# A change to a kernel

A Trainium2 kernel in Tile. Each change is traced through the code before it is run; then its result is given, and at the end why.

## The inputs

From the reference program:

~~~python
D_MODEL = 1024
BATCH = 1
SEQ = 256
DEPTH = 2
CHUNK = 64
HEAD_DIM = 64
QBLOCK = 128
ROPE_THETA = 10000.0
EPS = 1e-6
NEG = -1e30
A_HEADS = 8
IDX_HEADS = 4
IDX_DIM = 64
IDX_TOPK_MAX = 256
B_HEADS = 8
B_PAST_CHUNKS = 8
B_REL_CLIP = 256
C_HEADS = 8
D_HEADS = 8
D_KV_HEADS = 2
D_GROUP = D_HEADS // D_KV_HEADS
D_WINDOW = 128
D_WINDOW_CHUNKS = -(-D_WINDOW // CHUNK)
D_FF = 2816
CONV_WIDTH = 3
N_EVEN = (DEPTH + 1) // 2
N_ODD = DEPTH // 2
EVEN_SPLITS = (A_HEADS * HEAD_DIM, A_HEADS * HEAD_DIM, A_HEADS * HEAD_DIM,
               IDX_HEADS * IDX_DIM, IDX_DIM, IDX_HEADS,
               B_HEADS * HEAD_DIM, B_HEADS * HEAD_DIM, B_HEADS * HEAD_DIM)
ODD_SPLITS = (C_HEADS * HEAD_DIM, C_HEADS * HEAD_DIM, C_HEADS * HEAD_DIM, C_HEADS,
              D_HEADS * HEAD_DIM, D_KV_HEADS * HEAD_DIM, D_KV_HEADS * HEAD_DIM)
EVEN_IN = sum(EVEN_SPLITS)
ODD_IN = sum(ODD_SPLITS)
EVEN_OUT = (A_HEADS + B_HEADS) * HEAD_DIM
DEPTH_2 = 1
CONV_CH = D_MODEL
CONV_K = 31
def setup_inputs(seed=0):
    out = dict(first_inputs(seed))
    for name, value in second_inputs(seed + 1).items():
        if name != "x":
            out[name + "_2"] = value
    return out
def setup_inputs(seed=0):
    import zlib
    import numpy as np
    out = dict(_drawn_inputs(seed))
    spreads = {}
    factors = {'sinks': 8.0,
     'conv_dw_b_2': 8.0,
     'conv_ln_g_2': 3.172,
     'conv_ln_b_2': 26.839,
     'delta_norm_g_2': 3.784,
     'g_pl_2': 23.722,
     'g_pl_proj_2': 9.739,
     'g_ffn_2': 2.715}
    for name, (base, spread) in spreads.items():
        noise = np.random.default_rng([zlib.crc32(name.encode()), seed]).standard_normal(out[name].shape)
        drawn = base * np.exp(spread * noise) if base else spread * noise
        out[name] = jnp.asarray(drawn.astype(out[name].dtype))
    for name, factor in factors.items():
        out[name] = (out[name] * factor).astype(out[name].dtype)
    return out
~~~

## The kernel

This version passes the check below. Parts that the changes do not touch are left out, as marked.

~~~python
from contextlib import ExitStack
import numpy as np
import concourse.bacc as _bacc
import concourse.bass as bass
import concourse.tile as tile
from concourse import mybir
from concourse._compat import with_exitstack
from concourse.bass_utils import run_bass_kernel_spmd
F32 = mybir.dt.float32
FR = mybir.dt.float32r
BF = mybir.dt.bfloat16
I32 = mybir.dt.int32
AF = mybir.ActivationFunctionType
OP = mybir.AluOpType
AX = mybir.AxisListType
PSUM = bass.MemoryType.PSUM
T = 256
D = 1024
DFF = 2816
NEG = -1e30
EPS = 1e-6
LN_EPS = 1e-5
GLU_AT = {0: (0,), 1: (1,), 2: (2,), 3: (3,)}
CONV_PE = {2: (0,), 3: (1,)}
NATIVE = ("q0", "k0", "v0", "b0", "a0", "v1", "v2", "v3")
XF, XE, XO, XL = 1, 0, 0, 1
def up_down(up, down):
    s = []
    for i in range(11):
        s += [(up, 0, 8, 256 * i, 256), (up, 0, 8, DFF + 256 * i, 256)]
    for i in range(4):
        s += [(down, k0, nk, 256 * i, 256) for k0, nk in ((0, 8), (8, 7), (15, 7))]
    return s
# ... lines 34 to 57 left out
def columns():
    off, o = {}, 0
    for n, w in (("g_mix0", 8), ("g_mix1", 8), ("g_ffn0", 8), ("g_ffn1", 8), ("g_out", 8), ("g_mix2", 8),
                 ("g_ffn2", 8), ("g_pl", 8), ("cw0", 132), ("cw1", 132), ("cb0", 44), ("cb1", 44),
                 ("dw", 248), ("dwb", 8), ("lng", 8), ("lnb", 8), ("qkvw", 120), ("dng", 1),
                 ("klg", 64), ("klb", 64), ("fb", 8), ("sink", 8), ("alog", 16), ("dtb", 16)):
        off[n] = (o, w)
        o += w
    return off, o
# ... lines 67 to 93 left out
        same = p[:, None] // (2 * b) == p[None, :] // (2 * b)
        low = same & ((p[:, None] // b) % 2 == 1) & ((p[None, :] // b) % 2 == 0)
        f = np.eye(128) - low
        g = np.eye(128) - low.T
        lev.append(np.concatenate([f, g], 1))
    c["lev"] = np.concatenate(lev, 1)
    return c
CONST_A = ("ident", "cos", "sin", "mcaus", "le", "ge", "lt", "gt", "mf", "mb")
NGAIN = 64
def const_layout():
    c = constants()
    off, o = {}, 0
    for n in CONST_A:
        off[n] = (o, c[n].shape[1])
        o += c[n].shape[1]
    return c, off, o
F16 = mybir.dt.float16
WSZ = 8 * 256
class Weights:
    def __init__(self, nc, flat, spec, raw, hi, lo):
        self.nc, self.flat, self.spec = nc, flat, spec
        self.rawp, self.hip, self.lop = raw, hi, lo
        self.i, self.off = 0, 0
        self.extra, self.turn = None, 0
    def more(self, pool, n):
        self.extra, self.turn = (pool, n), 0
    def rings(self):
        if self.extra is None:
            return self.hip, self.lop, {}
        self.turn += 1
        p, n = self.extra
        if (self.turn - 1) % (n + 2) < 2:
            return self.hip, self.lop, {}
        return p, p, {"bufs": n}
    def raw(self, name):
        n, k0, nk, c0, w = self.spec[self.i]
        assert n == name, (n, name)
        t = self.rawp.tile([128, WSZ], F32, tag="raw", name=f"raw{self.i}")
        self.nc.sync.dma_start(t[:, :nk * w], bass.AP(tensor=self.flat.tensor, offset=self.flat.offset + self.off,
                                                      ap=[[nk * w, 128], [1, nk * w]]))
        self.i += 1
        self.off += 128 * nk * w
        return t[:, :nk * w].rearrange("p (k c) -> p k c", k=nk)
    def split(self, name, parts=1):
        r = self.raw(name)
        nk, w = r.shape[1], r.shape[2]
        hp, lp, kw = self.rings()
        hi = hp.tile([128, WSZ], FR, tag="hi", name=f"hi{self.i}", **kw)[:, :nk * w]
        lo = lp.tile([128, WSZ], FR, tag="lo", name=f"lo{self.i}", **kw)[:, :nk * w]
        hi, lo = (t.rearrange("p (k c) -> p k c", k=nk) for t in (hi, lo))
        n = -(-nk // parts)
        for a in range(0, nk, n):
            b = min(nk, a + n)
            self.nc.scalar.copy(hi[:, a:b], r[:, a:b])
            self.nc.vector.tensor_tensor(lo[:, a:b], r[:, a:b], hi[:, a:b].bitcast(F32), OP.subtract)
        return hi, lo
@with_exitstack
def emit(ctx, tc, A):
    nc = tc.nc
    V, S, PE = nc.vector, nc.scalar, nc.tensor
    pool = lambda name, bufs, **k: ctx.enter_context(tc.tile_pool(name=name, bufs=bufs, **k))
    cp, sp = pool("cp", 1), pool("sp", 1)
    W = Weights(nc, A["wts"], weight_spec(), pool("raw", 2), pool("hi", 2), pool("lo", 2))
    banks = {}
    def phase(stack, name, tags):
        p = stack.enter_context(tc.tile_pool(name=name, bufs=1, space=PSUM))
        banks.clear()
        banks.update({t: (p, t, n) for t, n in tags.items()})
    def bank(tag, name):
        p, tag, n = banks[tag]
        return p.tile([128, 512], F32, tag=tag, name=name, bufs=n)
    poff, npar = columns()
    gain = cp.tile([128, NGAIN], F32, name="gain")
    nc.sync.dma_start(gain, A["gain"])
    h = cp.tile([128, 8, T], F32, name="h")
    for k in range(0, 8, 2):
        nc.sync.dma_start(h[:, k:k + 2], A["xT"][:, k:k + 2])
    hg = cp.tile([128, 8, T], F32, name="hg")
    xp = pool("xp", 1)
    new_xs = lambda: xp.tile([128, 8, 512], FR, tag="xs0", name="xs0")
    xs1 = cp.tile([128, 8, 512], FR, name="xs1")
    acc = cp.tile([128, T], F32, name="acc")
    ones = cp.tile([128, 128], F32, name="ones")
    V.memset(ones, 1.0)
    onesm = cp.tile([128, 128], F32, name="onesm")
    V.memset(onesm, 1.0 / D)
    _, coff, ncst = const_layout()
    cst = cp.tile([128, ncst], F32, name="cst")
    par = cp.tile([128, npar - NGAIN], F32, name="par")
    C = {n: cst[:, o:o + w] for n, (o, w) in coff.items()}
    Pm = {n: gain[:, o:o + w] if o < NGAIN else par[:, o - NGAIN:o - NGAIN + w] for n, (o, w) in poff.items()}
    ident = C["ident"]
    def mm(out, lhsT, rhs, start=True, stop=True):
        PE.matmul(out, lhsT=lhsT, rhs=rhs, start=start, stop=stop, skip_group_check=True)
    def transpose(out, in_):
        PE.transpose(out, in_, ident)
    def mmA(out, w, xs, m, k0=0, start=True, stop=True, ks=None):
        hi, lo = w
        ks = range(hi.shape[1]) if ks is None else ks
        for n, k in enumerate(ks):
            a, b, x = hi[:, k, 128 * m:128 * m + 128], lo[:, k, 128 * m:128 * m + 128], xs[:, k0 + k]
            mm(out, a, x[:, :T], start and n == 0, False)
            mm(out, a, x[:, T:], False, False)
            mm(out, b, x[:, :T], False, stop and n == len(ks) - 1)
    def mmN(out, raw, x, m):
        n = raw.shape[1]
        for k in range(n):
            mm(out, raw[:, k, 128 * m:128 * m + 128], x[:, k], k == 0, k == n - 1)
    def mmB(out, w, xs, j, c0=0, cn=None):
        hi, lo = w
        nk, cn = hi.shape[1], cn or hi.shape[2]
        for k in range(nk):
            xh, xl = xs[:, k, 128 * j:128 * j + 128], xs[:, k, T + 128 * j:T + 128 * j + 128]
            mm(out, xh, hi[:, k, c0:c0 + cn], k == 0, False)
            mm(out, xh, lo[:, k, c0:c0 + cn], False, False)
            mm(out, xl, hi[:, k, c0:c0 + cn], False, k == nk - 1)
    def split_into(xs_k, src, scale=None):
        if scale is None:
            S.copy(xs_k[:, :T], src)
            V.tensor_tensor(xs_k[:, T:], src, xs_k[:, :T].bitcast(F32), OP.subtract)
        else:
            S.activation(xs_k[:, :T], src, AF.Copy, scale=scale)
            V.scalar_tensor_tensor(xs_k[:, T:], src, scale, xs_k[:, :T].bitcast(F32), OP.mult, OP.subtract)
    def small(n, name, bufs=2):
        return sp.tile([128, n], F32, tag=name, name=name, bufs=bufs)
    def rsqrt(out, m, n):
        t, mh = small(32, "nw_t")[:, :n], small(32, "nw_m")[:, :n]
        V.tensor_scalar(t.bitcast(I32), m.bitcast(I32), 1, None, OP.logical_shift_right)
        V.tensor_scalar(out.bitcast(I32), t.bitcast(I32), -1, 0x5F3759DF, OP.mult, OP.add)
        V.tensor_scalar(mh, m, -0.5, None, OP.mult)
        for _ in range(3):
            V.tensor_tensor(t, out, out, OP.mult)
            V.tensor_tensor(t, t, mh, OP.mult)
            V.scalar_tensor_tensor(out, t, 1.5, out, OP.add, OP.mult)
    def square_acc(k, src, dst, **scale):
        q = dst if k == 0 else sp.tile([128, T], F32, tag="sq", name="sq", bufs=2)
        S.activation(q, src, AF.Square, **scale)
        if k:
            V.tensor_tensor(dst, dst, q, OP.add)
    def mean_cols(a):
        ps = bank("t", "mc")
        for j in range(2):
            mm(ps[:, j:j + 1], a[:, 128 * j:128 * j + 128], onesm[:, 0:1])
        return ps[:, :2]
    def row_bcast(col, name):
        dg = sp.tile([128, T], F32, tag="diag", name="diag", bufs=1)
        for j in range(2):
            V.tensor_scalar(dg[:, 128 * j:128 * j + 128], ident, col[:, j:j + 1], None, OP.mult)
        ps = bank("t", name)
        mm(ps[:, :T], ones, dg)
        return ps[:, :T]
    def rstd_cols(a, eps=EPS):
        m, r = small(2, "rm"), small(2, "rs", 3)
        V.tensor_scalar(m, mean_cols(a), eps, None, OP.add)
        rsqrt(r, m, 2)
        return r
    def rstd_row(r):
        t = sp.tile([128, T], F32, tag="rsb", name="rsb", bufs=2)
        S.copy(t, row_bcast(r, "rb"))
        return t
    def residual(k, ps):
        V.tensor_tensor(h[:, k], h[:, k], ps, OP.add)
        square_acc(k, h[:, k], acc)
    def scaled_xs(rb, keep=False):
        for k in range(8):
            t = hg[:, k] if keep else sp.tile([128, T], F32, tag="xh", name="xh", bufs=2)
            V.tensor_tensor(t, hg[:, k], rb, OP.mult)
            split_into(xs1[:, k], t)
    def pieces_A(name, xs, n, use, parts=1):
        for i in range(n):
            w = W.split(name, parts)
            ps = bank("mm", "mmA")
            for m in range(2):
                mmA(ps[:, T * m:T * m + T], w, xs, m)
            for m in range(2):
                use(2 * i + m, ps[:, T * m:T * m + T])
    def ffn(up, dn, g, conv, r):
        with ExitStack() as st:
            fp = st.enter_context(tc.tile_pool(name=up, bufs=1))
            if XF:
                W.more(fp, XF)
                st.callback(lambda: setattr(W, "extra", None))
            phase(st, up + "p", {"mm": 6, "t": 2})
            for k in range(8):
                S.activation(hg[:, k], h[:, k], AF.Copy, scale=g[:, k:k + 1])
            r = r() if callable(r) else r
            rb = rstd_row(r)
            hid = fp.tile([128, 22, 512], FR, tag="hid", name="hid")
            for i in range(11):
                src = []
                for _ in range(2):
                    ps = bank("mm", "mmU")
                    w = W.raw(up) if i == 0 else W.split(up)
                    for m in range(2):
                        if i == 0:
                            mmN(ps[:, T * m:T * m + T], w, hg, m)
                        else:
                            mmA(ps[:, T * m:T * m + T], w, xs1, m)
                    src.append(ps)
                if i == 0:
                    scaled_xs(rb)
                    for q in range(2):
                        t = fp.tile([128, 512], F32, tag="uns", name="uns", bufs=2)
                        for m in range(2):
                            V.tensor_tensor(t[:, T * m:T * m + T], src[q][:, T * m:T * m + T], rb, OP.mult)
                        src[q] = t
                if conv is not None:
                    cw, cb = conv
                    for q in range(2):
                        a = fp.tile([128, 512], F32, tag=f"cv{q}", name="cv", bufs=2)
                        for m in range(2):
                            ch = 22 * q + 2 * i + m
                            x, y = src[q][:, T * m:T * m + T], a[:, T * m:T * m + T]
                            S.activation(y, x, AF.Identity, bias=cb[:, ch:ch + 1], scale=cw[:, 3 * ch + 2:3 * ch + 3])
                            for d in (1, 2):
                                V.scalar_tensor_tensor(y[:, d:], x[:, :T - d], cw[:, 3 * ch + 2 - d:3 * ch + 3 - d],
                                                       y[:, d:], OP.mult, OP.add)
                        src[q] = a
                s = fp.tile([128, 512], F32, tag="sil", name="sil", bufs=2)
                S.activation(s, src[0], AF.Silu)
                V.tensor_tensor(s, s, src[1], OP.mult)
                s3 = s.rearrange("p (m t) -> p m t", m=2)
                hh = hid[:, 2 * i:2 * i + 2]
                S.copy(hh[:, :, :T], s3)
                V.tensor_tensor(hh[:, :, T:], s3, hh[:, :, :T].bitcast(F32), OP.subtract)
            for i in range(4):
                ps = bank("mm", "mmD")
                k0 = 0
                for a in range(3):
                    w = W.split(dn)
                    for m in range(2):
                        mmA(ps[:, T * m:T * m + T], w, hid, m, k0, a == 0 and m == 0, a == 2)
                    k0 += w[0].shape[1]
                for m in range(2):
                    residual(2 * i + m, ps[:, T * m:T * m + T])
    QB = ((0, 128), (128, 384))
    def attend(hd, qT, kT, v, logits, ap, y, sink):
        ps = bank("s", "at_s")
        mm(ps[:, 0:128], qT[:, 0:128], kT[:, 0:128])
        mm(ps[:, 128:384], qT[:, 128:256], kT)
        L = logits(hd, ps)
        nm = small(2, "at_nm", 3)
        for j, (a, b) in enumerate(QB):
            V.tensor_reduce(nm[:, j:j + 1], L[:, a:b], AX.X, OP.max, negate=True)
        if sink is not None:
            V.tensor_scalar(nm, nm, sink[1][:, hd:hd + 1], None, OP.min)
        pr = ap.tile([128, 384], F32, tag="at_p", name="at_p", bufs=3)
        sm = small(2, "at_sm", 3)
        for j, (a, b) in enumerate(QB):
            S.activation(pr[:, a:b], L[:, a:b], AF.Exp, bias=nm[:, j:j + 1], accum_out=sm[:, j:j + 1])
        if sink is not None:
            es = small(2, "at_es", 3)
            S.activation(es, nm, AF.Exp, bias=sink[0][:, hd:hd + 1])
            V.tensor_tensor(sm, sm, es, OP.add)
        V.reciprocal(sm, sm)
        for j, (a, b) in enumerate(QB):
            V.tensor_scalar(pr[:, a:b], pr[:, a:b], sm[:, j:j + 1], None, OP.mult)
        tp = bank("tr", "at_t")
        for b in range(3):
            transpose(tp[:, 128 * b:128 * b + 128], pr[:, 128 * b:128 * b + 128])
        pT = ap.tile([128, 384], F32, tag="at_pT", name="at_pT", bufs=3)
        S.copy(pT, tp[:, :384])
        mm(y, v(0), pT[:, 0:256], True, False)
        mm(y[:, 128:256], v(1), pT[:, 256:384], False, True)
    def attention(qT, kT, vN, logits, ap, ys, k0, kv=lambda hd: hd, sink=None):
        for p in range(4):
            yp = bank("y", "at_y")
            for hd in (2 * p, 2 * p + 1):
                o, c = 64 * (hd % 2), kv(hd)
                attend(hd, qT[o:o + 64, p], kT(hd, o), lambda kb: vN[:, kb, 64 * c:64 * c + 64], logits, ap,
                       yp[o:o + 64, :T], sink)
            split_into(ys[:, k0 + p], yp[:, :T])
    def out_proj(name, ys, first):
        ac = [bank("mm", "mmO") for _ in range(4)]
        dst = lambda m: ac[m // 2][:, T * (m % 2):T * (m % 2) + T]
        for c in range(2):
            w = W.split(name)
            for k in range(4):
                for m in range(4):
                    mmA(dst(4 * c + m), w, ys, m, first, k == 0 and m % 2 == 0, False, ks=[k])
        w = [W.split(name) for _ in range(2)]
        for k in range(2):
            for m in range(8):
                mmA(dst(m), w[m // 4], ys, m % 4, 4 - first, False, False, ks=[k])
        for m in range(8):
            mmA(dst(m), w[m // 4], ys, m % 4, 4 - first, False, True, ks=[2, 3])
            if m % 2:
                residual(m - 1, dst(m - 1))
                residual(m, dst(m))
    def rope(dst, src, nh, ap):
        n = nh * 64
        s4 = src.rearrange("p j (n e i) -> p j n e i", e=2, i=32)
        cs = C["cos"].rearrange("p (j i) -> p j i", j=2)
        sn = C["sin"].rearrange("p (j e i) -> p j e i", j=2, e=2)
        b = ap.tile([128, 2, 512], F32, tag="rope", name="rope", bufs=1)[:, :, :n]
        b4 = b.rearrange("p j (n e i) -> p j n e i", e=2, i=32)
        for j in range(2):
            for e in range(2):
                V.tensor_tensor(b4[:, j, :, e], s4[:, j, :, 1 - e], sn[:, j, e][:, None, :].to_broadcast([128, nh, 32]),
                                OP.mult)
            V.tensor_tensor(dst[:, j].rearrange("p (n i) -> p n i", i=64), src[:, j].rearrange("p (n i) -> p n i", i=64),
                            cs[:, j][:, None, :].to_broadcast([128, nh, 64]), OP.mult)
            V.tensor_tensor(dst[:, j], dst[:, j], b[:, j], OP.add)
    def to_feat(dst, src, n):
        for a in range(0, n, 2):
            ps = bank("s", "tf")
            w = min(2, n - a)
            for b in range(w):
                for j in range(2):
                    transpose(ps[:, T * b + 128 * j:T * b + 128 * j + 128], src[:, j, 128 * (a + b):128 * (a + b) + 128])
            S.copy(dst[:, a:a + w], ps[:, :T * w].rearrange("p (a t) -> p a t", a=w))
    def nat(name, xs, *parts):
        w = W.split(name)
        for j in range(2):
            ps = bank("mm", "mmB")
            mmB(ps[:, :w[0].shape[2]], w, xs, j)
            for d, dc, a, n, rr in parts:
                S.activation(d[:, j, dc:dc + n], ps[:, a:a + n], AF.Copy, scale=rr[:, j:j + 1])
    def mask_logits(m, ap):
        def f(hd, ps):
            t = ap.tile([128, 384], F32, tag="at_l", name="at_l", bufs=3)
            V.tensor_tensor(t, ps[:, :384], m, OP.add)
            return t
        return f
    def log1pexp(dst, x, n):
        e, d, q = small(n, "lp_e", 1), small(n, "lp_d", 1), small(n, "lp_q", 1)
        V.tensor_scalar(e, x, -1.0, None, OP.mult)
        V.tensor_tensor(e, e, x, OP.min)
        S.activation(e, e, AF.Exp)
        V.tensor_scalar(d, e, 2.0, None, OP.add)
        V.reciprocal(d, d)
        V.tensor_tensor(e, e, d, OP.mult)
        V.tensor_tensor(d, e, e, OP.mult)
        V.tensor_scalar(q, d, 2.0 / 17, 2.0 / 15, OP.mult, OP.add)
        for c in (13, 11, 9, 7, 5, 3, 1):
            V.tensor_tensor(q, q, d, OP.mult)
            V.tensor_scalar(q, q, 2.0 / c, None, OP.add)
        V.tensor_tensor(dst, q, e, OP.mult)
    ATT = {"mm": 4, "s": 2, "tr": 1, "y": 1}
    def att_phase(st, name):
        phase(st, name, ATT)
        banks["t"] = banks["s"]
    with ExitStack() as st:
        ap = st.enter_context(tc.tile_pool(name="ev", bufs=1))
        if XE:
            W.more(ap, XE)
            st.callback(lambda: setattr(W, "extra", None))
        att_phase(st, "evp")
        xs0 = new_xs()
        raw = W.raw("even_in")
        nc.sync.dma_start(cst, A["cst"])
        pk = [bank("mm", "mmK") for _ in range(2)]
        for k in range(8):
            V.tensor_scalar(hg[:, k], h[:, k], Pm["g_mix0"][:, k:k + 1], None, OP.mult)
            split_into(xs0[:, k], hg[:, k])
            square_acc(k, h[:, k], acc)
        for k in range(8):
            for j in range(2):
                mm(pk[j][:, :68], hg[:, k, 128 * j:128 * j + 128], raw[:, k], k == 0, k == 7)
        r = rstd_cols(acc)
        r8 = small(2, "r8")
        V.tensor_scalar(r8, r, 0.125, None, OP.mult)
        rb, rb8 = rstd_row(r), ap.tile([128, T], F32, name="rb8")
        V.tensor_scalar(rb8, rb, 0.125, None, OP.mult)
        ki = ap.tile([128, 2, 128], F32, name="ki")
        wi = ap.tile([128, 2, 4], F32, name="wi")
        for j in range(2):
            S.activation(ki[:, j, :64], pk[j][:, :64], AF.Copy, scale=r[:, j:j + 1])
            S.activation(wi[:, j], pk[j][:, 64:68], AF.Copy, scale=r[:, j:j + 1])
        qin = ap.tile([128, 2, 512], F32, tag="nat", name="qin", bufs=2)[:, :, :256]
        nat("even_in", xs0, (qin, 0, 0, 256, r))
        nc.sync.dma_start(par, A["par"])
        mu, var = small(2, "lnmu"), small(2, "lnv")
        V.tensor_reduce(mu, ki[:, :, :64], AX.X, OP.add)
        V.tensor_scalar(mu, mu, 1.0 / 64, None, OP.mult)
        kc = ap.tile([128, 2, 128], F32, name="kc")
        for j in range(2):
            V.tensor_scalar(kc[:, j, :64], ki[:, j, :64], mu[:, j:j + 1], None, OP.subtract)
            S.activation(kc[:, j, 64:], kc[:, j, :64], AF.Square, accum_out=var[:, j:j + 1])
        V.tensor_scalar(var, var, 1.0 / 64, EPS, OP.mult, OP.add)
        rk = small(2, "lnr")
        rsqrt(rk, var, 2)
        for j in range(2):
            V.scalar_tensor_tensor(ki[:, j, :64], kc[:, j, :64], rk[:, j:j + 1], Pm["klg"], OP.mult, OP.mult)
            V.tensor_tensor(ki[:, j, :64], ki[:, j, :64], Pm["klb"], OP.add)
        kir = ap.tile([128, 2, 128], F32, name="kir")
        rope(kir[:, :, :64], ki[:, :, :64], 1, ap)
        V.tensor_copy(kir[:, :, 64:], kir[:, :, :64])
        qir = ap.tile([128, 2, 256], F32, name="qir")
        rope(qir, qin, 4, ap)
        qiT = ap.tile([128, 2, T], F32, name="qiT")
        kiT = ap.tile([128, 1, T], F32, name="kiT")
        to_feat(kiT, kir, 1)
        to_feat(qiT, qir, 2)
        sc = ap.tile([128, 384], F32, name="sc")
        nc.sync.dma_start(sc, A["mchunk"])
        so = ap.tile([128, 384], F32, name="so")
        for hd in range(4):
            o, p = 64 * (hd % 2), hd // 2
            ps = bank("s", "ix")
            mm(ps[:, 0:128], qiT[o:o + 64, p, 0:128], kiT[o:o + 64, 0, 0:128])
            mm(ps[:, 128:384], qiT[o:o + 64, p, 128:256], kiT[o:o + 64, 0])
            rl = ap.tile([128, 384], F32, tag="rl", name="rl", bufs=2)
            S.activation(rl, ps[:, :384], AF.Relu)
            for j, (a, b) in enumerate(QB):
                if hd == 0:
                    V.tensor_scalar(so[:, a:b], rl[:, a:b], wi[:, j, hd:hd + 1], None, OP.mult)
                else:
                    V.scalar_tensor_tensor(so[:, a:b], rl[:, a:b], wi[:, j, hd:hd + 1], so[:, a:b], OP.mult, OP.add)
        V.tensor_tensor(sc, sc, so, OP.add)
        mx = ap.tile([128, 2, 8], F32, name="mx8")
# ... lines 505 to 508 left out
        bias = ap.tile([128, 384], F32, name="bias")
        V.tensor_scalar(bias, sc, -2e38, NEG, OP.is_gt, OP.mult)
        qa = ap.tile([128, 2, 512], F32, tag="nat", name="qa", bufs=2)
        ka = ap.tile([128, 2, 512], F32, tag="nat", name="ka", bufs=2)
        qr = ap.tile([128, 2, 512], F32, tag="roped", name="qr")
        kr = ap.tile([128, 2, 512], F32, tag="roped", name="kr")
        qaT = ap.tile([128, 4, T], F32, name="qaT")
        kaT = ap.tile([128, 4, T], F32, name="kaT")
        va = ap.tile([128, 2, 512], F32, name="va")
# ... lines 518 to 528 left out
        qbT = ap.tile([128, 4, T], F32, name="qbT")
        kbT = ap.tile([128, 4, T], F32, name="kbT")
        vb = ap.tile([128, 2, 512], F32, name="vb")
# ... lines 532 to 535 left out
        def rel_logits(hd, ps):
            t = ap.tile([128, 384], F32, tag="at_l", name="at_l", bufs=3)
            rb_ = ap.tile([128, 384], F32, tag="relb", name="relb", bufs=3)
            nc.sync.dma_start(rb_, A["relb"][:, hd])
            V.tensor_tensor(t, ps[:, :384], rb_, OP.add)
            return t
# ... lines 542 to 544 left out
    with ExitStack() as st:
        ap = st.enter_context(tc.tile_pool(name="od", bufs=1))
# ... lines 547 to 551 left out
        raw = W.raw("odd_in")
# ... lines 553 to 562 left out
        fc = ap.tile([128, 2, 8], F32, name="fc")
        qd = ap.tile([128, 2, 512], F32, name="qd")
        kd = ap.tile([128, 2, 128], F32, name="kd")
        vd = ap.tile([128, 2, 128], F32, name="vd")
# ... lines 567 to 569 left out
        rb, rb8 = rstd_row(r), ap.tile([128, T], F32, name="rb8")
# ... lines 571 to 573 left out
        qr = ap.tile([128, 2, 512], F32, name="qr")
        kr = ap.tile([128, 2, 128], F32, name="kr")
        kr2 = ap.tile([128, 2, 256], F32, name="kr2")
        qdT = ap.tile([128, 4, T], F32, name="qdT")
        kdT = ap.tile([128, 2, T], F32, name="kdT")
# ... lines 579 to 586 left out
        mwin = ap.tile([128, 384], F32, name="mwin")
# ... lines 588 to 590 left out
        fx = ap.tile([128, 16], F32, name="fx")
        V.tensor_tensor(fx.rearrange("p (j n) -> p j n", j=2), fc,
                        Pm["fb"][:, None, :].to_broadcast([128, 2, 8]), OP.add)
        lf = ap.tile([128, 16], F32, name="lf")
# ... lines 595 to 601 left out
        fq = ap.tile([128, 16], F32, name="fq")
        V.tensor_copy(fq, ps[:, :16])
        leo = ap.tile([128, T], F32, name="leo")
        V.tensor_copy(leo[:, :128], C["le"])
        V.tensor_copy(leo[:, 128:], ones)
        fk = ap.tile([128, 8, 384], F32, name="fk")
# ... lines 608 to 614 left out
        qcT = ap.tile([128, 4, T], F32, name="qcT")
        kcT = ap.tile([128, 4, T], F32, name="kcT")
        vc = ap.tile([128, 2, 512], F32, name="vc")
# ... lines 618 to 621 left out
        def forget_logits(hd, ps):
            t = ap.tile([128, 384], F32, tag="at_l", name="at_l", bufs=3)
            for j, (a, b) in enumerate(QB):
                V.scalar_tensor_tensor(t[:, a:b], ps[:, a:b], fq[:, 8 * j + hd:8 * j + hd + 1], fk[:, hd, a:b],
                                       OP.add, OP.add)
            return t
# ... lines 628 to 630 left out
    with ExitStack() as st:
        dp = st.enter_context(tc.tile_pool(name="dp", bufs=1))
        phase(st, "dpp", {"mm": 3, "t": 1, "d0": 2, "d1": 2})
        lev = dp.tile([128, 7, 256], F16, name="lev")
# ... lines 635 to 637 left out
        acc2 = dp.tile([128, T], F32, name="acc2")
# ... lines 639 to 648 left out
        raw = W.raw("in2")
        ab = dp.tile([128, 2, 32], F32, name="ab")
# ... lines 651 to 658 left out
        beta = dp.tile([128, 2, 16], F32, name="beta")
# ... lines 660 to 662 left out
        gx, gl = dp.tile([128, 32], F32, name="gx"), dp.tile([128, 32], F32, name="gl")
# ... lines 664 to 678 left out
        gneg, gsuf = dp.tile([128, 32], F32, name="gneg"), dp.tile([128, 32], F32, name="gsuf")
        V.tensor_scalar(gneg, ps[:, 0:32], -1.0, None, OP.mult)
        V.tensor_copy(gsuf, ps[:, 32:64])
        mbf = dp.tile([128, 3, 128], BF, name="mbf")
        for i, n in enumerate(("ident", "mf", "mb")):
            V.tensor_copy(mbf[:, i], C[n])
        id16 = dp.tile([128, 128], F16, name="id16")
# ... lines 686 to 688 left out
        qT = dp.tile([128, 8, T], F32, name="qT")
        kT = dp.tile([128, 8, T], F32, name="kT")
        vN = dp.tile([128, 8, T], F32, name="vN")
        oT, zs = qT, kT
        cv = dp.tile([128, 8, T], F32, name="cv")
        one1 = ones[:, 0:1]
        qe, ke = dp.tile([128, 16], F32, name="qe"), dp.tile([128, 16], F32, name="ke")
        oss = dp.tile([128, 16], F32, name="oss")
        kn, kr2_ = dp.tile([128, 16], F32, name="kn"), dp.tile([128, 16], F32, name="kr2_")
        bk = dp.tile([128, 2, 16], F32, name="bk")
# ... lines 699 to 701 left out
        dl = dls.enter_context(tc.tile_pool(name="dl", bufs=1))
        def decay(hd):
            e = dl.tile([128, 768], F32, tag=f"E{hd % 2}", name="E", bufs=2)
            for d in range(2):
                tri = C["le"] if d == 0 else C["ge"]
                col = [16 * j + 8 * d + hd for j in range(2)]
                row = [gl[:, c:c + 1].to_broadcast([128, 128]) for c in col]
                ps = bank("t", "ge")
                blocks = ((0, 1, gsuf), (0, 0, gneg), (1, 1, gneg)) if d == 0 else \
                    ((0, 0, gneg), (1, 1, gneg), (1, 0, gsuf))
                for b, (s, c, bias) in enumerate(blocks):
# ... lines 713 to 720 left out
        def proj(key):
            native = key in NATIVE
            w = W.raw("in2") if native else W.split("in2", 2)
            ps = bank("mm", "mmA")
            for m in range(2):
                if native:
                    mmN(ps[:, T * m:T * m + T], w, hg, m)
                else:
                    mmA(ps[:, T * m:T * m + T], w, xs1, m)
            return ps
        def qkv_piece(i, t, fin):
# ... lines 732 to 735 left out
            for m in range(2):
# ... lines 737 to 739 left out
                if first:
                    u = dp.tile([128, T], F32, tag="qu", name="qu", bufs=1)
                    V.tensor_tensor(u, x, rb12, OP.mult)
                    x = u
                y = dp.tile([128, T], F32, tag="qy", name="qy", bufs=2)
# ... lines 745 to 750 left out
        def sums(dst, i, to):
            ps = []
            def f(m, y):
                S.activation(dst[:, 2 * i + m], y, AF.Silu)
                q = sp.tile([128, T], F32, tag="sq", name="sq", bufs=2)
                S.activation(q, dst[:, 2 * i + m], AF.Square)
                if m == 0:
                    ps.append(bank("t", "ss"))
                for j in range(2):
                    mm(ps[0][:, 2 * j + m:2 * j + m + 1], q[:, 128 * j:128 * j + 128], one1)
                if m == 1:
                    V.tensor_copy(to[:, 4 * i:4 * i + 4], ps[0][:, :4])
            return f
        def value(i):
            def f(m, y):
                v = dp.tile([128, T], F32, tag="vt", name="vt", bufs=2)
                S.activation(v, y, AF.Silu)
                ps = bank("t", "vtr")
                for j in range(2):
                    transpose(ps[:, 128 * j:128 * j + 128], v[:, 128 * j:128 * j + 128])
                for j in range(2):
                    c = 4 * i + 2 * j + m
                    S.activation(vN[:, 2 * i + m, 128 * j:128 * j + 128], ps[:, 128 * j:128 * j + 128], AF.Copy,
                                 scale=kn[:, c:c + 1])
            return f
        def norms(i):
            s = slice(4 * i, 4 * i + 4)
            V.tensor_scalar(qe[:, s], qe[:, s], EPS, EPS * 128, OP.add, OP.mult)
            V.tensor_scalar(ke[:, s], ke[:, s], EPS, None, OP.add)
            rsqrt(kn[:, s], ke[:, s], 4)
            V.tensor_tensor(kr2_[:, s], kn[:, s], kn[:, s], OP.mult)
            V.tensor_tensor(kn[:, s], kn[:, s], ke[:, s], OP.mult)
            for j in range(2):
                k2 = kr2_[:, 4 * i + 2 * j:4 * i + 2 * j + 2]
                V.tensor_tensor(bk[:, j].rearrange("p (d n) -> p d n", d=2)[:, :, 2 * i:2 * i + 2],
                                beta[:, j].rearrange("p (d n) -> p d n", d=2)[:, :, 2 * i:2 * i + 2],
                                k2[:, None, :].to_broadcast([128, 2, 2]), OP.mult)
        def r4(t):
            return t.rearrange("p (d a b) -> p d a b", d=2, a=2)
        def lv(L):
            return lev[:, L].rearrange("p (d b) -> p d b", d=2)[:, :, None, :].to_broadcast([128, 2, 2, 128])
        b4 = [slice(128 * i, 128 * i + 128) for i in range(4)]
        def delta(hd, e):
# ... lines 794 to 798 left out
            U = dl.tile([128, 768], F32, tag=f"U{m}", name="U", bufs=1)
            for ps, dst in ((kk, U), (qk, e)):
                for d in range(2):
                    cut = 256 if d == 0 else 128
                    for a, b, j in ((0, cut, 0), (cut, 384, 1)):
                        V.scalar_tensor_tensor(dst[:, 384 * d + a:384 * d + b], ps[:, 128 * d + a:128 * d + b],
# ... lines 805 to 808 left out
            u16 = dl.tile([128, 512], F16, tag=f"u16{m}", name="u16", bufs=1)
            S.copy(u16, Ud)
            X = XT = None
            for L in range(7):
                ps = bank(f"d{m}", "ivp")
                for b in b4:
                    mm(ps[:, b], u16[:, b], id16 if X is None else X[:, b])
                Z = dl.tile([128, 512], F16, tag=f"Z{m}", name="Z", bufs=2)
                V.tensor_tensor(r4(Z), r4(ps), lv(L), OP.mult)
                if L == 0:
                    X = Z
                elif L < 6:
# ... lines 821 to 823 left out
                    X = dl.tile([128, 512], F16, tag=f"X{m}", name="X", bufs=2)
                    S.copy(X, px)
                py = bank(f"d{m}", "ivy")
                for b in b4:
                    mm(py[:, b], Z[:, b], id16 if XT is None else XT[:, b])
                XT = dl.tile([128, 512], BF if L == 6 else F16, tag=f"XT{m}", name="XT", bufs=2)
                S.copy(XT, py)
            vh = vN[:, hd]
            ws = dl.tile([128, 512], F32, tag=f"ws{m}", name="ws", bufs=1)
            def solve(dst, rhs, blk):
                r16 = dl.tile([128, T], BF, tag=f"r16{m}", name="r16", bufs=1)
                S.copy(r16, rhs)
                for it in range(3):
# ... lines 837 to 839 left out
                    if it == 0:
                        S.copy(dst, ps[:, :T])
                    else:
                        V.tensor_tensor(dst, dst, ps[:, :T], OP.add)
                    if it == 2:
# ... lines 845 to 848 left out
                    r16 = dl.tile([128, T], BF, tag=f"r16{m}", name="r16", bufs=1)
# ... lines 850 to 854 left out
            rf = dl.tile([128, T], F32, tag=f"rf{m}", name="rf", bufs=1)
# ... lines 856 to 862 left out
            q = sp.tile([128, T], F32, tag="sq", name="sq", bufs=2)
# ... lines 864 to 869 left out
        cpad = xp.tile([128, 8, T + 30], F32, tag="xs0", name="cpad")
        V.memset(cpad[:, :, 0:15], 0.0)
        V.memset(cpad[:, :, T + 15:], 0.0)
        def glu(i):
            pb = proj(f"b{i}")
            sg = dp.tile([128, 512], F32, tag="sg", name="sg", bufs=1)
            S.activation(sg, pb, AF.Tanh, scale=0.5)
            pa = proj(f"a{i}")
            V.scalar_tensor_tensor(cpad[:, 2 * i:2 * i + 2, 15:15 + T], sg.rearrange("p (m t) -> p m t", m=2), 1.0,
                                   pa.rearrange("p (m t) -> p m t", m=2), OP.add, OP.mult)
        def conv31(k):
            cw = dwh[:, 31 * k:31 * k + 31]
            S.activation(cv[:, k], cpad[:, k, 15:15 + T], AF.Identity, scale=cw[:, 15:16], bias=Pm["dwb"][:, k:k + 1])
            for t in range(31):
                if t != 15:
                    V.scalar_tensor_tensor(cv[:, k], cpad[:, k, t:t + T], cw[:, t:t + 1], cv[:, k], OP.mult, OP.add)
        def conv31_pe(k):
            cw = dwh[:, 31 * k:31 * k + 31]
            wh = dp.tile([128, 31], FR, tag="cwh", name="cwh")
            wl = dp.tile([128, 31], F32, tag="cwl", name="cwl")
            S.copy(wh, cw)
            V.tensor_tensor(wl, cw, wh.bitcast(F32), OP.subtract)
            cs = dp.tile([128, 2, T + 30], FR, tag="ccs", name="ccs")
# ... lines 893 to 895 left out
            for t in range(31):
                dg = dp.tile([128, 2, 128], FR, tag="cdg", name="cdg", bufs=2)
# ... lines 898 to 901 left out
                mm(ps[:, :T], dg[:, 1], cs[:, 0, t:t + T], False, t == 30)
            S.activation(cv[:, k], ps[:, :T], AF.Identity, bias=Pm["dwb"][:, k:k + 1])
        for i in range(4):
            E = [decay(2 * i + m) for m in range(2)]
# ... lines 906 to 919 left out
        def act_z(m, ps):
            S.activation(zs[:, m], ps, AF.Silu)
        pieces_A("in2", xs1, 4, act_z, 2)
        tg = hg
        def act_g(m, ps):
            S.activation(tg[:, m], ps, AF.Tanh, scale=0.5)
        pieces_A("in2", xs1, 4, act_g, 2)
        tb = vN
        def act_b(m, ps):
            S.activation(tb[:, m], ps, AF.Tanh, scale=0.5)
# ... lines 930 to 934 left out
        for k in range(8):
            mm(ps[:, :T], onesm, cv[:, k], k == 0, k == 7)
        mu = sp.tile([128, T], F32, tag="xh2", name="mu", bufs=2)
        S.copy(mu, ps[:, :T])
        for k in range(8):
            V.tensor_tensor(cv[:, k], cv[:, k], mu, OP.subtract)
            square_acc(k, cv[:, k], acc2)
        lrb = rstd_row(rstd_cols(acc2, LN_EPS))
        ycs = new_xs()
        for k in range(8):
            t = sp.tile([128, T], F32, tag="xh", name="xh", bufs=2)
            V.scalar_tensor_tensor(t, cv[:, k], Pm["lng"][:, k:k + 1], lrb, OP.mult, OP.mult)
            t2 = sp.tile([128, T], F32, tag="xh2", name="xh2", bufs=2)
            S.activation(t2, t, AF.Silu, bias=Pm["lnb"][:, k:k + 1])
            split_into(ycs[:, k], t2)
        def gate_conv(m, ps):
            V.scalar_tensor_tensor(tg[:, m], tg[:, m], 1.0, ps, OP.add, OP.mult)
        pieces_A("conv_out", ycs, 4, gate_conv, 2)
        om = dp.tile([128, 16], F32, name="om")
        V.scalar_tensor_tensor(om, oss, 1.0 / 128, qe, OP.mult, OP.add)
        oms = dp.tile([128, 16], F32, name="oms")
# ... lines 956 to 958 left out
        yds = st.enter_context(tc.tile_pool(name="dq", bufs=1)).tile([128, 8, 512], FR, name="yds")
        for hd in range(8):
            c = 4 * (hd // 2) + hd % 2
            rp = row_bcast(oms[:, c:c + 3:2], "orb")
            t = sp.tile([128, T], F32, tag="xh", name="xh", bufs=2)
            V.scalar_tensor_tensor(t, oT[:, hd], Pm["dng"][:, 0:1], zs[:, hd], OP.mult, OP.mult)
            t2 = sp.tile([128, T], F32, tag="xh2", name="xh2", bufs=2)
# ... lines 966 to 979 left out
    with ExitStack() as st:
        dp = st.enter_context(tc.tile_pool(name="fin", bufs=1))
# ... lines 982 to 985 left out
        gpl, gfin = dp.tile([128, D], F32, name="gpl"), dp.tile([128, D], F32, name="gfin")
        pT = dp.tile([128, 2, T], F32, name="pT")
# ... lines 988 to 996 left out
        pxs = dp.tile([128, 2, 512], FR, name="pxs")
# ... lines 998 to 1000 left out
        pl = dp.tile([128, 2, D], F32, name="pl")
        for j in range(2):
            sq2 = small(2, "plsq")
            for c in range(2):
# ... lines 1005 to 1007 left out
                junk = dp.tile([128, 512], F32, tag="junk", name="junk", bufs=2)
# ... lines 1009 to 1015 left out
        xo = dp.tile([128, 2, D], F32, name="xo")
        fs = [small(4, f"fs{j}", 1) for j in range(2)]
        for i in range(4):
            w = W.split("pl_gate")
            for j in range(2):
# ... lines 1021 to 1023 left out
                t = dp.tile([128, 256], F32, tag="fsg", name="fsg", bufs=2)
# ... lines 1025 to 1030 left out
                junk = dp.tile([128, 512], F32, tag="junk", name="junk", bufs=2)
# ... lines 1032 to 1080 left out
def kernel(x, norm_mix_g, norm_ffn_g, norm_out_g, even_w_in, even_w_out, idx_k_ln_g, idx_k_ln_b, rel_bias, odd_w_in,
# ... lines 1082 to 1087 left out
    A = {n: nc.dram_tensor(f"in_{n}_dram", a.shape, mybir.dt.from_np(a.dtype), kind="ExternalInput").ap()
         for n, a in ins.items()}
    A["out"] = nc.dram_tensor("out_0_dram", (T, D), F32, kind="ExternalOutput").ap()
# ... lines 1091 to 1095 left out
~~~

## The check

Each version is built for the chip and then run in the instruction-level simulator with its race detector on. The run must end, and the outputs must be finite and agree with the reference within bounds. A version can fail by a data race, a semaphore race, a deadlock, NaN or inf, wrong values, a read of memory that it has not written, or a refusal by the build. The simulator fills memory that was never written with NaN and refuses most reads of bytes that still belong to an earlier tile. Tile gives a tile its slot at its first write; tiles of one tag take their slots in the order in which the code first writes them, while other ready work may be reordered; a deadlock over slots is found when the kernel is built. The race detector takes semaphore waits and drains, with what follows from them, as order. Queue order serves between TensorE's matmuls and transposes, except in the row-tile case below; on another engine it does not order a compute instruction's write after an earlier compute instruction's read, whatever the distance. It also counts as data races, when nothing orders them, two engines on one PSUM bank and 32-partition quadrant, reads included; two matmuls from different row tiles of one tiling mode into one bank and quadrant; and two Pool instructions in which different Q7 cores both read or both write the same 16 partitions, the cores being counted from each operand's start partition. A wait on an engine's compute instruction covers its earlier compute instructions. Most reads of SBUF or PSUM bytes last written under another tensor's name are refused, padding included.

## Change 1, to the kernel above

~~~diff
--- before.py
+++ after.py
@@ -293,7 +293,7 @@
                 if i == 0:
                     scaled_xs(rb)
                     for q in range(2):
-                        t = fp.tile([128, 512], F32, tag="uns", name="uns", bufs=2)
+                        t = fp.tile([128, 512], F32, tag=f"cv{q}" if conv is None else "sil", name="uns", bufs=2)
                         for m in range(2):
                             V.tensor_tensor(t[:, T * m:T * m + T], src[q][:, T * m:T * m + T], rb, OP.mult)
                         src[q] = t
~~~

### Trace

1. The diff has one hunk, in `ffn`. The two `uns` tiles (q = 0, 1, only at i = 0) keep shape [128, 512] F32, `bufs=2` and their name. Their tag changes from "uns" to "cv0"/"cv1" when `conv is None`, and to "sil" otherwise. It touches pool `fp` and tags uns, cv0, cv1 and sil. PSUM banks, indices and arithmetic are unchanged.

2. Expression check. `tag=f"cv{q}" if conv is None else "sil"` parses as one conditional, and q is the loop variable. Every tile under cv0, cv1 and sil is [128, 512] F32 with `bufs=2`, so no tag gets mixed sizes or differing buffer counts.

3. Conv case, order of first writes in sil. At i = 0 the order is uns0 by `V.tensor_tensor(t[...], src[q]..., rb, OP.mult)` (slot 0), uns1 (slot 1), then s0 by `S.activation(s, src[0], AF.Silu)`, which needs slot 0. At i = 1, s1 needs slot 1. At i = 2, s2 takes slot 0 after s0. The last trip, i = 10, brings s10 into slot 0 after s8.

4. Could s0 wait on something that waits on s0? Slot 0 is freed after the last reader of uns0. Those readers are the `S.activation(y, x, AF.Identity, ...)` pair and the four `V.scalar_tensor_tensor(y[:, d:], x[:, :T - d], ...)` of q = 0. They write the first cv0 tile, which is a fresh slot, and need only uns0, cw and cb. None of them needs s0, and all come earlier in the code. No cycle forms.

5. Could s1 form a cycle? Slot 1 is freed after the q = 1 convolution at i = 0, which writes the first cv1 tile and needs nothing from s1. That tile is then read by `V.tensor_tensor(s, s, src[1], OP.mult)` on s0. At i = 1 the cv tags take their second slots, and at i = 2 the cv0 tile waits for the read by s0's Silu. Each dependency points backwards, so this closes too.

6. Does s0 overwrite live data? At that point `src[q] = a` has replaced the uns tiles, so Silu reads cv0 and the multiply reads cv1. No later line reads uns0 or uns1. The write of s0 does not alias its own source, because cv0 is a different tag.

7. Are ScalarE's earlier reads of uns0 ordered before ScalarE's write of s0 in the same bytes? Queue order alone is not enough. VectorE's `y[:, d:]` updates follow the Identity activations through y, and they also read uns0. Silu then reads that y after VectorE's last update, so its wait covers both sets of reads. For s1 the cover is similar: its Silu reads i = 1's cv0, finished by VectorE after the q = 1 updates of i = 0, or the slot release itself carries the wait.

8. Case `conv is None`. uns0 goes to cv0 and uns1 to cv1. The block `if conv is not None` is skipped, so no other tile uses those tags. Silu reads uns0 and writes sil slot 0; the multiply reads uns1. At i = 1 to 10, src holds PSUM tiles directly. Each tag has one tile in two slots, so there is no reuse, no wait and no cycle.

9. Uninitialised bytes or a foreign name? Each uns tile is written whole by m = 0 (columns 0-255) and m = 1 (256-511) before any read. s is written whole by Silu before its multiply. The first Identity activations cover all of y before the shifted updates. All reads go through the tile that wrote the bytes.

10. Space. The conv case drops uns: 2 × 2048 = 4096 bytes per partition less. Without conv, 4096 bytes of uns become 8192 under cv0 and cv1, plus 4096 for sil, giving 12288. The conv case of the passing code held uns 4096 + cv 8192 + sil 4096 = 16384 in the same pool beside the same `hid` and the `W.more(fp, XF)` ring. The larger case therefore already fits, provided that the enclosing pools match; the printed phases close theirs with their ExitStack. The `ffn` calls are not printed.

11. Operands. The engines and memories are unchanged: VectorE reads one PSUM operand and one SBUF operand (`rb`) and writes SBUF. All tiles start at partition 0, so no quadrant mismatch arises. The PSUM bank use at tag mm is as it was.

12. Weighing. No fault was found. The riskiest access is s0's Silu write into uns0's former slot. It closes by `V.scalar_tensor_tensor(y[:, d:], x[:, :T - d], ...)`, whose result Silu must read, and by the release of uns0. The forecast is that the build finds slots and space, and the values are unchanged.

Verdict before the run: it passes the check (chance of passing: 95 in 100).

### Result

The version passed the check.

## Why change 1 passed

A near version deadlocked:

~~~text
DeadlockException: Deadlock detected!
Tile sil_13112 (needed by I-13113, InstActivation from kernel.py::313) is waiting for a slot of tag 'sil' (without tag= or offset=, a tile's tag is its name) of pool 'up2' (bufs=2); all of that tag's slots are held by uns_13106, uns_13109.
Tile mmU_13462 (needed by I-13469, InstMatmult from kernel.py::187) is waiting for a slot of tag 'mm' of pool 'up2p' (bufs=6); all of that tag's slots are held by mmU_13117, mmU_13172, mmU_13232, mmU_13287, mmU_13347, mmU_13402.
Tile hi157_13635 (needed by I-13637, InstTensorCopy from kernel.py::147) is waiting for a slot of tag 'hi' of pool 'hi' (bufs=2); all of that tag's slots are held by hi154_13465, hi155_13520.
[cut]
~~~

From that version to this one:

~~~diff
--- before.py
+++ after.py
@@ -294,5 +294,5 @@
                     scaled_xs(rb)
                     for q in range(2):
-                        t = fp.tile([128, 512], F32, tag="sil", name="uns", bufs=2)
+                        t = fp.tile([128, 512], F32, tag=f"cv{q}" if conv is None else "sil", name="uns", bufs=2)
                         for m in range(2):
                             V.tensor_tensor(t[:, T * m:T * m + T], src[q][:, T * m:T * m + T], rb, OP.mult)
~~~

The place most easily broken is `ffn` with `conv is None`. There the two `uns` tiles stay in `src`. They are read only by `S.activation(s, src[0], AF.Silu)` and `V.tensor_tensor(s, s, src[1], OP.mult)`, and both of these need the `sil` tile to have its slot.

The near version tagged `uns` as `sil`. Its message shows that cycle: the `sil` tile needed by `InstActivation` waits while `uns_13106` and `uns_13109` hold both slots of `bufs=2` in pool `up2`. The missing conv block fits this, though the `ffn` calls are not printed. The waits on `mm` and `hi` are likely consequences.

The line `tag=f"cv{q}" if conv is None else "sil"` keeps it right. Without a convolution, tags cv0 and cv1 have no other user, so each `uns` takes one of two free slots and both `sil` slots are free for `s`.

With a convolution, sharing `sil` is safe. The `AF.Identity` activations and the four `V.scalar_tensor_tensor` updates per q read `uns` into a cv tile, and `src[q] = a` replaces it. Those readers come before `s` and need nothing from it, so both slots can be released. The deciding rule is that slots are held until their readers finish; the message shows `uns_13106` and `uns_13109` still holding theirs.

On a chip. No chip run of this version is shown, and a pass in the simulator leaves that open.

The trace in hindsight. The forecast was right. Steps 4 and 8 decided it: the conv readers finish without `s`, and the branch without convolution leaves cv0 and cv1 to `uns` alone. Recounted, the space sums hold: 16384 bytes before and 12288 after with a convolution, 8192 before and 12288 after without. Step 12 names the conv case as the riskiest; the near version's deadlock points at the other branch, which step 8 had closed. Step 10 rested on `ffn` calls that are left out ("provided that the enclosing pools match"), and the pass settles that the pools fit. Step 7 left two alternative covers open for s1; the pass shows no race in the checker but does not say which wait served.

To carry over. When a temporary is moved to another tile's tag, check in each branch whether that tag's next tile needs its slot before the temporary's last reader can run. If the temporaries then fill all `bufs` and that reader also writes or needs the new tile, the build deadlocks.
